# A change to a kernel

A Trainium2 kernel in Tile. Each change is traced through the code before it is run; then its result is given, and at the end why.

## The inputs

From the reference program:

~~~python
D_MODEL = 2048
BATCH = 1
SEQ = 256
DEPTH = 2
MIX_WIDTH = D_MODEL
HY_WIDTH = MIX_WIDTH // 2
HY_ORDER = 2
HY_DIRS = 2
HY_EMB = 33
HY_BANDS = (HY_EMB - 1) // 2
HY_FFN = 64
HY_RATE_MIN = 3.07
HY_RATE_MAX = 15.35
SHORT_CONV = 3
GLA_WIDTH = MIX_WIDTH - HY_WIDTH
GLA_HEADS = 4
GLA_DK = GLA_WIDTH // (2 * GLA_HEADS)
GLA_DV = GLA_WIDTH // GLA_HEADS
GLA_RANK = 16
GLA_TAU = 16.0
GLA_CHUNK = 64
RW_HEAD = 64
RW_HEADS = D_MODEL // RW_HEAD
RW_DECAY_LORA = 96
RW_ICLR_LORA = 96
RW_GATE_LORA = 256
RW_LOG_DECAY_MAX = 0.606531
RW_GN_EPS = 64e-5
D_FF = 4 * D_MODEL
NORM_EPS = 1e-6
N_EVEN = (DEPTH + 1) // 2
N_ODD = DEPTH // 2
PROJ_SPLITS = (3 * HY_WIDTH, GLA_HEADS * GLA_DK, GLA_HEADS * GLA_DK, GLA_WIDTH, GLA_WIDTH, GLA_RANK, GLA_RANK)
IN_WIDTH = sum(PROJ_SPLITS)
kernel_name = 'hybrid_hyena_gla_rwkv7_encoder'
_first_inputs = setup_inputs
~~~

The reference program's inputs, by name, type and shape:

~~~text
x: float32 [1, 256, 2048]
c: float32 [1, 2048]
mix_norm_g: float32 [1, 2048]
mix_ada_w: float32 [1, 2048, 6144]
mix_ada_b: float32 [1, 6144]
ab_w_in: float32 [1, 2048, 6176]
ab_w_out: float32 [1, 2048, 2048]
hy_conv_w: float32 [1, 3, 3072]
hy_conv_b: float32 [1, 3072]
hy_ffn_w1: float32 [1, 33, 64]
hy_ffn_b1: float32 [1, 64]
hy_freq1: float32 [1, 64]
hy_ffn_w2: float32 [1, 64, 64]
hy_ffn_b2: float32 [1, 64]
hy_freq2: float32 [1, 64]
hy_ffn_w3: float32 [1, 64, 4096]
hy_decay: float32 [1, 4096]
hy_skip: float32 [1, 2, 1024]
gla_up: float32 [1, 2, 16, 512]
gla_up_b: float32 [1, 2, 512]
gla_norm_g: float32 [1, 1024]
tm_norm_g: float32 [1, 2048]
tm_ada_w: float32 [1, 2048, 6144]
tm_ada_b: float32 [1, 6144]
rw_mu: float32 [1, 6, 2048]
rw_w_r: float32 [1, 2048, 2048]
rw_w_k: float32 [1, 2048, 2048]
rw_w_v: float32 [1, 2048, 2048]
rw_w0: float32 [1, 2, 2048]
rw_w1: float32 [1, 2, 2048, 96]
rw_w2: float32 [1, 2, 96, 2048]
rw_a0: float32 [1, 2, 2048]
rw_a1: float32 [1, 2, 2048, 96]
rw_a2: float32 [1, 2, 96, 2048]
rw_g1: float32 [1, 2048, 256]
rw_g2: float32 [1, 256, 2048]
rw_k_k: float32 [1, 2048]
rw_k_a: float32 [1, 2048]
rw_r_k: float32 [1, 32, 64]
rw_gn_g: float32 [1, 2048]
rw_gn_b: float32 [1, 2048]
rw_w_o: float32 [1, 2048, 2048]
ffn_norm_g: float32 [2, 2048]
ffn_ada_w: float32 [2, 2048, 6144]
ffn_ada_b: float32 [2, 6144]
ffn_w1: float32 [2, 2048, 8192]
ffn_w2: float32 [2, 8192, 2048]
final_norm_g: float32 [2048]
~~~

## The kernel

This version passes the check below. Parts that the changes do not touch are left out, as marked.

~~~python
import math
from contextlib import ExitStack
import numpy as np
import concourse.bass as bass
from concourse import mybir
F32 = mybir.dt.float32
F32R = mybir.dt.float32r
AF = mybir.ActivationFunctionType
ALU = mybir.AluOpType
AX = mybir.AxisListType
PSUM = bass.MemoryType.PSUM
P = 128
T = 256
D = 2048
KT = D // P
NB = 512
KG = 4
FF = 8192
EPS = 1e-6
SUBS = ("mix", "f0", "tm", "f1")
FP, FX = 1, 8
ADA = (("mix", 0), ("mix", 1), ("mix", 2), ("f0", 0), ("f0", 1), ("tm", 0), ("tm", 1), ("f0", 2), ("f1", 0), ("f1", 1), ("tm", 2), ("f1", 2))
RATE = {"mix": 5.0, "f0": 2.2, "tm": 2.0, "f1": 2.0}
BG, IV, CH = 8, 12, 7
def _weight_blocks(w):
    k, n = w.shape
    return w.reshape(k // (KG * P), KG, P, n // NB, NB).transpose(3, 0, 2, 1, 4)
def _cols(v):
    return np.asarray(v).reshape(-1, P).T
class _Pack:
    def __init__(self):
        self.parts, self.at, self.n = [], {}, 0
    def add(self, name, a):
        full = np.zeros((P, a.shape[1]), np.float32)
        full[: a.shape[0]] = a
        self.parts.append(full)
        self.at[name] = (self.n, a.shape[1])
        self.n += a.shape[1]
    def array(self):
        return np.concatenate(self.parts, axis=1)
def _hyena_constants():
# ... lines 42 to 46 left out
    f = np.concatenate([co, si], axis=1)
    kim = f[:, T : T + P].copy()
    kre = f[:, :P].copy()
    kre[:, 0] = alt
    f[:, T] = alt
    g = np.concatenate([co.T, si.T], axis=0) * (2.0 / (2 * T))
    g[0] = 1.0 / (2 * T)
    g[T] = alt / (2 * T)
    tiles = lambda a: np.concatenate(np.split(a, a.shape[0] // P, axis=0), axis=1).astype(np.float32)
    tl = np.linspace(0.0, 1.0, T, dtype=np.float32)
    w = ((2.0 * math.pi / T) * np.arange(T, dtype=np.float32)).astype(np.float32)
    bands = np.linspace(1e-4, 15, 16, dtype=np.float32)
    a = (bands[:, None] * w[None, :]).astype(np.float32).astype(np.float64)
    z = np.concatenate([tl[None, :], np.cos(a), -np.sin(a)], axis=0).astype(np.float32)
    return {"F": tiles(f), "G": tiles(g), "Fim0": tiles(kim), "Fa0": tiles(kre), "zT": z, "nt": -_cols(tl)}
def _block_tri(c, strict, rev):
    i = np.arange(P)
    same = (i[:, None] // c) == (i[None, :] // c)
    d = i[None, :] - i[:, None]
    if rev:
        d = -d
    return (same & (d > 0 if strict else d >= 0)).astype(np.float32)
def _gla_constants():
    o = {}
    for d in range(2):
        m = _block_tri(64, False, d == 1)
        o[f"tri{d}"] = m / 16.0
        o[f"gm{d}"] = m
    return o
# ... lines 76 to 146 left out
    rk = _Pack()
# ... lines 148 to 155 left out
    lo = np.concatenate([l1[0], l1[1], l2[0], l2[1], np.asarray(i["rw_g1"])[0]], axis=1)
# ... lines 157 to 178 left out
class Build:
    def __init__(self, ctx, tc, A, out, at, stages=None, dbg=None):
        self.ctx, self.tc, self.nc, self.A, self.out, self.at = ctx, tc, tc.nc, A, out, at
        self.stages = stages or SUBS + ("final",)
        self.dbg = dbg or {}
        self.n = 0
        self.label = "io"
    def name(self, s="t"):
        self.n += 1
        return f"{self.label}_{s}_{self.n}"
    def t(self, pool, shape, tag, bufs=None, dt=F32):
        return pool.tile(list(shape), dt, name=self.name(tag), tag=tag, bufs=bufs)
    def pool(self, ctx, name, bufs=1, **kw):
        return ctx.enter_context(self.tc.tile_pool(name=name, bufs=bufs, **kw))
    def dump(self, key, ap):
        if key in self.dbg:
            self.nc.sync.dma_start(self.dbg[key], ap)
# ... lines 196 to 198 left out
        self.wp = self.pool(ctx, "wp", bufs=3)
# ... lines 200 to 207 left out
        self.mm = self.pool(ctx, "mm", bufs=4, space=PSUM)
        self.ps = self.pool(ctx, "ps", bufs=4, space=PSUM)
# ... lines 210 to 224 left out
        self.ada_done, self.ada_out, self.ahead = {}, {}, None
# ... lines 226 to 240 left out
    def load_x(self):
        self.open_x(self.A["x"].rearrange("(j p) d -> p j d", p=P))
        self.ssq = self.t(self.small, [P, 2, 4], "ssq")
        for j in range(2):
            for b in range(4):
                self.square_sum(j, b)
    def open_work(self):
        self.hp = self.pool(self.wstack, self.name("hp"), bufs=4, reuse_waits="tile")
        self.ws = self.pool(self.wstack, self.name("ws"), bufs=3, reuse_waits="tile")
    def open_x(self, src):
        self.x = self.t(self.pool(self.xstack, self.name("xp"), side="right", reuse_waits="tile"), [P, 2, D], "x")
        self.nc.scalar.dma_start(self.x, src)
    def v(self, name):
        o, n = self.at[name]
        return self.pv[:, o : o + n]
    def ada_all(self):
        units = [(s, third, b, g) for s, third in self.queue for b in range(4) for g in range(KT // KG)]
        if ("mix", 1) in self.queue:
            n = 8 * KT // KG
            units[:n] = sorted(units[:n], key=lambda u: u[2])
        def load(s, third, b, g):
            w = self.t(self.wp, [P, KG, NB], "w")
            self.nc.sync.dma_start(w, self.A["ada_" + s][4 * third + b, g])
            return w
        nxt = load(*units[0]) if units else None
# ... lines 266 to 270 left out
    def bg(self, n=1):
        for _ in range(n):
            if self.ahead not in (None, self.label) or next(self.gen, None) is None:
                return False
        return True
    def bg_gen(self, n):
        for _ in range(n):
            if self.bg():
                yield 1
    def need(self, s, third, b=3):
        while self.ada_done.get((s, third), -1) < b:
            self.bg()
        return self.ada_out[(s, third)]
# ... lines 284 to 320 left out
    def square_sum(self, j, b):
        junk = self.t(self.tmp, [P, NB], "u")
        self.nc.scalar.activation(junk, self.x[:, j, b * NB : (b + 1) * NB], AF.Square, accum_out=self.ssq[:, j, b : b + 1])
    def rstd(self, total, n, eps, shape):
        nc = self.nc
        v = self.t(self.small, shape, "rv")
# ... lines 327 to 336 left out
    def row_rstd(self):
        nc = self.nc
        tot = self.t(self.small, [P, 2], "tot")
        nc.vector.tensor_reduce(tot, self.ssq, AX.X, ALU.add)
        return self.rstd(tot, D, EPS, [P, 2])
    def norm_t(self, s, split=True):
        h, step = self.norm_steps(s, split)
        for b in range(4):
            step(b)
        return (lambda k: [a[:, k % 8, :] for a in h[k // 8]]) if split else h
    def norm_steps(self, s, split=True):
        nc = self.nc
        r = self.row_rstd()
# ... lines 350 to 356 left out
        def step(b):
            sh, gs = self.need(s, 0, b), self.need(s, 1, b)
            for k2 in range(2 * b, 2 * b + 2):
                pt = self.t(self.ps, [P, 2, T], "ps")
                for q in range(2):
                    k = 2 * k2 + q
                    for j in range(2):
                        nc.tensor.matmul(pt[:, q, j * P : (j + 1) * P], lhsT=self.x[:, j, k * P : (k + 1) * P], rhs=dg[:, j, :], start=True, stop=True)
                if not split:
                    for q in range(2):
                        k = 2 * k2 + q
                        o = h[k // 8][:, k % 8, :]
                        if q == 0:
                            nc.scalar.activation(o, pt[:, q, :], AF.Identity, bias=sh[:, k : k + 1], scale=gs[:, k : k + 1])
                        else:
                            nc.vector.tensor_scalar(o, pt[:, q, :], gs[:, k : k + 1], sh[:, k : k + 1], ALU.mult, ALU.add)
                    continue
                u = self.t(self.tmp, [P, 2, T], "u")
                hi, lo = (a[:, 2 * k2 % 8 : 2 * k2 % 8 + 2, :] for a in h[k2 // 4])
                for q in range(2):
                    k = 2 * k2 + q
                    nc.scalar.activation(hi[:, q, :], pt[:, q, :], AF.Identity, bias=sh[:, k : k + 1], scale=gs[:, k : k + 1])
                    nc.vector.tensor_scalar(u[:, q, :], pt[:, q, :], gs[:, k : k + 1], sh[:, k : k + 1], ALU.mult, ALU.add)
                nc.gpsimd.tensor_tensor(lo, u, hi, ALU.subtract)
        return h, step
    def split(self, a, hi, lo, eng=None):
        self.nc.scalar.copy(hi, a)
        (eng or self.nc.vector).tensor_tensor(lo, a, hi, ALU.subtract)
    def parts(self, w, nj=2):
        n = w.shape[1]
        for i in range(0, n, n // 2):
            a = w[:, i : i + n // 2]
            wh, wl = [self.t(self.ws, [P, n // 2, w.shape[2]], t, dt=F32R) for t in ("wh", "wl")]
            self.nsplit += 1
            self.split(a, wh, wl, self.nc.gpsimd if self.nsplit % 8 in self.pool_share else None)
            for j in range(n // 2):
                yield i + j, wh[:, j, :], wl[:, j, :]
    def load(self, name, n, g, pools):
        p = pools[self.n % len(pools)]
        w = self.t(p, [P, KG, NB], "w")
        self.nc.sync.dma_start(w, self.A[name][n, g])
        self.due += self.rate
        while self.due >= 1.0:
            self.due -= 1.0
            self.bg()
        return w
    def prod(self, out, l, r, start, stop):
        mm = self.nc.tensor.matmul
        mm(out, lhsT=l[0], rhs=r[0], start=start, stop=False)
        mm(out, lhsT=l[0], rhs=r[1], start=False, stop=False)
        mm(out, lhsT=l[1], rhs=r[0], start=False, stop=stop)
    def feat_steps(self, name, n, act, pools):
        pt = [self.t(self.mm, [P, 2, T], "mm") for _ in range(2)]
        def step(g):
            w = self.load(name, n, g, pools)
            for j, wh, wl in self.parts(w):
                k = g * KG + j
                for q in range(4):
                    c = slice(q * P, (q + 1) * P)
                    self.prod(pt[q // 2][:, q % 2, :], (wh[:, c], wl[:, c]), act(k), k == 0 and q % 2 == 0, k == KT - 1 and q % 2 == 1)
        return pt, step
    def feat_block(self, name, n, act, pools):
        pt, step = self.feat_steps(name, n, act, pools)
        for g in range(KT // KG):
            step(g)
        return pt
    def tok_block(self, name, n, ks, act, pools):
        pt = [self.t(self.mm, [P, NB], "mm") for _ in range(2)]
        for g in range(ks[0] // KG, ks[1] // KG):
            w = self.load(name, n, g, pools)
            for j, wh, wl in self.parts(w):
                k = g * KG + j
                hi, lo = act(k)
                for m in range(2):
                    c = slice(m * P, (m + 1) * P)
                    self.prod(pt[m], (hi[:, c], lo[:, c]), (wh, wl), k == ks[0], k == ks[1] - 1)
        return pt
    def residual(self, s, n, pt, last=True):
        nc = self.nc
        gate = self.need(s, 2)
        sl = slice(n * NB, (n + 1) * NB)
        if n == 0 and last:
            self.ssq = self.t(self.small, [P, 2, 4], "ssq")
        for m in range(2):
            u = self.t(self.tmp, [P, NB], "u")
            nc.vector.tensor_tensor(u, pt[m], gate[:, sl], ALU.mult)
            nc.vector.tensor_tensor(self.x[:, m, sl], self.x[:, m, sl], u, ALU.add)
            if last:
                self.square_sum(m, n)
    def hc(self, name):
        o, n = self.at["hc"][name]
        return self.hcv[:, o : o + n]
    def sine(self, ps, b, f):
        nc = self.nc
        pool = self.tmp
        y = self.t(pool, [64, T], "u")
        nc.vector.tensor_scalar(y, ps, self.hc(b)[:64], self.hc(f)[:64], ALU.add, ALU.mult)
        n = self.t(pool, [64, T], "u")
        magic = 12582912.0
# ... lines 456 to 465 left out
    def filters(self, bp, spec):
        nc, A = self.nc, self.A
        ps = self.t(self.ps, [64, T], "ps")
        nc.tensor.matmul(ps, lhsT=self.hc("hy_w1")[:33], rhs=self.hc("zT")[:33], start=True, stop=True)
        f = self.sine(ps, "hy_ffn_b1", "hy_freq1")
        ps = self.t(self.ps, [64, T], "ps")
        nc.tensor.matmul(ps, lhsT=self.hc("hy_w2")[:64], rhs=f, start=True, stop=True)
        f = self.sine(ps, "hy_ffn_b2", "hy_freq2")
        F, Fi, Fa = self.hc("F"), self.hc("Fim0"), self.hc("Fa0")
        yield 1
# ... lines 476 to 523 left out
    def spectral(self, bp, src, k, cb):
        nc = self.nc
        F = self.hc("F")
# ... lines 527 to 546 left out
    def short_conv(self, bp, pt, n):
        nc = self.nc
        u = self.t(bp, [P, 4, T], "b")
        for q in range(4):
            c = n * 4 + q
            w = [self.v(f"cw{j}")[:, c : c + 1] for j in range(3)]
            src = pt[q // 2][:, q % 2, :]
            nc.scalar.activation(u[:, q, :], src, AF.Identity, bias=self.v("cb")[:, c : c + 1], scale=w[1])
            nc.vector.scalar_tensor_tensor(u[:, q, 1:], src[:, : T - 1], w[0], u[:, q, 1:], ALU.mult, ALU.add)
            nc.vector.scalar_tensor_tensor(u[:, q, : T - 1], src[:, 1:], w[2], u[:, q, : T - 1], ALU.mult, ALU.add)
        return u
    def to_time(self, bp, u):
        nc = self.nc
        o = self.t(bp, [P, 2, NB], "b")
        for tt in range(2):
            pt = self.t(self.ps, [P, NB], "ps")
            for q in range(4):
                nc.tensor.transpose(pt[:, q * P : (q + 1) * P], u[:, q, tt * P : (tt + 1) * P], self.ident)
            nc.scalar.copy(o[:, tt, :], pt)
        return o
    def spectrum(self, spec, o):
        while len(spec) <= o:
            next(self.fil, None)
        return spec[o]
    def hyena(self, bp, yp, spec, lhs, cb, first):
        nc = self.nc
        G = self.hc("G")
# ... lines 574 to 594 left out
    def gla(self, bp, yp, lhs):
        nc, A = self.nc, self.A
        H = 4
# ... lines 598 to 602 left out
        for k, wh, wl in self.parts(wlr):
# ... lines 604 to 667 left out
        S = {}
# ... lines 669 to 684 left out
        G = [self.t(bp, [P, 1024], "b") for _ in range(2)]
# ... lines 686 to 718 left out
        for k2 in range(4):
# ... lines 720 to 726 left out
    def mix(self):
        nc = self.nc
        with ExitStack() as st:
# ... lines 730 to 737 left out
            self.fil = self.filters(bp, spec)
            h, norm = self.norm_steps("mix")
            lhs = lambda k: [a[:, k % 8, :] for a in h[k // 8]]
            self.rate = 0.0
            sw = st.enter_context(ExitStack())
            wq = self.pool(sw, "wq")
            first = [self.feat_steps("w_in", n, lhs, [wq]) for n in (0, 2)]
            for b in range(4):
                while self.ada_done.get(("mix", 1), -1) < b:
                    next(self.fil, None)
                    self.bg(n=6)
                norm(b)
                self.bg(n=2)
                first[0][1](b)
                self.bg(n=2)
                first[1][1](b)
            self.rate = RATE["mix"]
            sw.close()
            self.xstack.close()
            yp = self.pool(st, "yp", bufs=4, reuse_waits="tile")
            y = [self.hyena(bp, yp, spec, lhs, cb, first) for cb in range(2)]
            y += self.gla(bp, yp, lhs)
            yh = [[self.t(self.hp, [P, KT // 2, T], "h", dt=F32R) for _ in range(2)] for _ in range(2)]
            for i in range(4):
                if "y" in self.dbg:
                    nc.sync.dma_start(self.dbg["y"][:, 4 * i : 4 * i + 4, :], y[i])
                for q in range(0, 4, 2):
                    c = slice(i % 2 * 4 + q, i % 2 * 4 + q + 2)
                    self.split(y[i][:, q : q + 2, :], *(a[:, c, :] for a in yh[i // 2]))
            yl = lambda k: [a[:, k % 8, :] for a in yh[k // 8]]
        self.open_x(self.A["x"].rearrange("(j p) d -> p j d", p=P))
        for n in range(4):
            pt = self.tok_block("w_out", n, (0, KT), yl, [self.wp])
            self.residual("mix", n, pt)
    def rc(self, name):
        for pack, t in self.rcv.items():
            if name in self.at[pack]:
                o, n = self.at[pack][name]
                return t[:, o : o + n]
    def pt(self, shape):
        self.npt += 1
        return self.t(self.ps, shape, "ps") if self.npt % 2 else self.t(self.mm, shape, "mm")
    def weave(self, *streams):
        live = [[0.0, g, n] for g, n in streams if g is not None]
        while live:
            s = min(live, key=lambda s: (s[0] + 0.5) / s[2])
            s[0] += 1
            if next(s[1], None) is None:
                live.remove(s)
    def take(self, gen, n):
        for _ in range(n):
            if gen is not None and next(gen, None) is not None:
                yield 1
    def inv_sqrt(self, v, pool, tag, bufs=None):
        nc = self.nc
        r, q = (self.t(pool, list(v.shape), tag, bufs=bufs) for _ in range(2))
        nc.scalar.activation(r, v, AF.Ln)
        nc.scalar.activation(r, r, AF.Exp, scale=-0.5)
        nc.vector.scalar_tensor_tensor(q, r, -0.5, r, ALU.mult, ALU.mult)
        nc.vector.tensor_tensor(q, q, v, ALU.mult)
        return r, q
    def mixed(self, h, xx, j, k, o):
        self.nc.vector.scalar_tensor_tensor(o, xx[k // 8][:, k % 8, :], self.v(f"mu{j}")[:, k : k + 1], h[k // 8][:, k % 8, :], ALU.mult, ALU.add)
    def open_linear(self, st, bufs):
        self.ws = self.pool(st, self.name("ws"), bufs=bufs, reuse_waits="tile")
        self.xt = self.pool(st, self.name("xt"), bufs=bufs, reuse_waits="tile")
    def rwkv_linear(self, name, n, j, out):
        nc = self.nc
        xd = self.xd[j]
        def ahead(i):
            u = self.t(self.xt, [P, 2, T], "xu", bufs=2)
            nc.sync.dma_start(u, xd[:, 2 * i : 2 * i + 2, :])
            x = [self.t(self.xt, [P, 2, T], t, dt=F32R) for t in ("xh", "xl")]
            self.split(u, *x, nc.gpsimd)
            if i % 2 == 0:
                ahead.w = self.load(name, n, i // 2, [self.wp])
            w = [self.t(self.ws, [P, 2, NB], t, dt=F32R) for t in ("wh", "wl")]
            self.split(ahead.w[:, 2 * (i % 2) : 2 * (i % 2) + 2], *w, self.lo_eng)
            return x, w
        pt = [self.t(self.mm, [P, 2, T], "mm") for _ in range(2)]
        nxt = ahead(0)
        yield 1
        for i in range(KT // 2):
            x, w = nxt
            if i < KT // 2 - 1:
                nxt = ahead(i + 1)
            for k2 in range(2):
                k = 2 * i + k2
                for q in range(4):
                    c = slice(q * P, (q + 1) * P)
                    self.prod(pt[q // 2][:, q % 2, :], [a[:, k2, c] for a in w], [a[:, k2, :] for a in x], k == 0 and q % 2 == 0, k == KT - 1 and q % 2 == 1)
                yield 1
        out = out()
        for q in range(2):
            nc.scalar.copy(out[:, 2 * q : 2 * q + 2, :], pt[q])
    def rwkv(self):
        nc, A, tc = self.nc, self.A, self.tc
        self.wstack.close()
        xs = tc.dram_tile([P, 2, D], F32, name="x_spill")
        self.xd = {j: tc.dram_tile([P, KT, T], F32, name=f"mix{j}") for j in (0, 2, 3)}
        yd = tc.dram_tile([P, KT, T], F32, name="y_spill")
        self.ab = [tc.dram_tile([P, 2304], F32, name=f"ab{p}") for p in range(16)]
        self.nd = [tc.dram_tile([P, 2, 1024], F32, name=f"nd{b}") for b in range(4)]
        self.rx = [tc.dram_tile([4, 32, 1024], F32, name=f"rx{b}") for b in range(4)]
        self.rt = [tc.dram_tile([4, 32, 1024], F32, name=f"rt{b}") for b in range(4)]
        self.npt, self.lo_eng = 0, nc.vector
        with ExitStack() as st:
            kp = self.pool(st, "kp", reuse_waits="tile")
            self.hg = self.t(kp, [P, 2, T], "hg")
            self.pc = self.t(kp, [P, 16, 2, 4], "pc")
            self.ksc = self.t(kp, [P, 2, KT], "ksc")
            nc.vector.tensor_scalar(self.ksc[:, 0, :], self.v("ka"), 0.5, None, ALU.mult)
            nc.vector.tensor_scalar(self.ksc[:, 1, :], self.v("ka"), -0.5, 1.0, ALU.mult, ALU.add)
            vp = self.pool(st, "vp", reuse_waits="tile")
            vt = {}
            def values(n, pool):
                def tiles():
                    vt[n] = self.t(pool, [P, 4, T], "v")
                    return vt[n]
                yield from self.rwkv_linear("rw_v", n, 3, tiles)
            st1 = st.enter_context(ExitStack())
            self.open_linear(st1, 3)
            rk = self.pool(st1, "rk", reuse_waits="tile")
            self.rcv = {}
            for n, pool in (("rc", kp), ("rc1", rk)):
                self.rcv[n] = self.t(pool, [P, A[n].shape[1]], n)
                nc.scalar.dma_start(self.rcv[n], A[n])
            self.hw = self.t(rk, [97, 2, T], "hw")
            self.ha = self.t(rk, [97, 2, T], "ha")
            def mains(n):
                k, r = (self.t(rk, [P, 4, T], t, bufs=2) for t in ("k", "r"))
                yield from self.rwkv_linear("rw_k", n, 2, lambda: k)
                mains.keys = self.norm_keys(rk, n, k)
                mains.out = r, k
                yield from self.rwkv_linear("rw_r", n, 0, lambda: r)
            with ExitStack() as st2:
                self.hp = self.pool(st2, "hp", bufs=4, reuse_waits="tile")
                h = self.norm_t("tm", False)
                nc.scalar.dma_start(xs, self.x)
                self.xstack.close()
                xx = [self.t(self.hp, [P, 8, T], "h") for _ in range(2)]
                for i in range(2):
                    a, o = h[i], xx[i]
                    nc.gpsimd.tensor_tensor(o[:, :, 1 : T - 1], a[:, :, : T - 2], a[:, :, 2:], ALU.add)
                    nc.gpsimd.tensor_copy(o[:, :, 0], a[:, :, 1])
                    nc.gpsimd.tensor_copy(o[:, :, T - 1], a[:, :, T - 2])
                    nc.vector.scalar_tensor_tensor(o, o, 0.5, a, ALU.mult, ALU.subtract)
                self.rate = 0.0
                mixes = self.spill_mixes(h, xx)
                for _ in range(8):
                    next(mixes)
                self.weave((self.lora(h, xx), 16), (mixes, 16), (mains(0), 34))
            self.ep = self.pool(st, "ep", side="right", reuse_waits="tile")
            with st1:
                p1 = self.pool(st1, "p1", reuse_waits="tile")
                for n in range(4):
                    (r, k), (kk, kh) = mains.out, mains.keys
                    up = [None, None]
                    def lane(o):
                        for i in range(2):
                            p = 4 * n + 2 * i + o
                            if o == 0:
                                up[i] = self.t(p1, [97, 4, T], "up", bufs=2)
                                nc.sync.dma_start(up[i], A["rw_up"][p // 2])
                            c = p % 4
                            yield from self.rwkv_keys(p1, p, r[:, c, :], k[:, c, :], kk[:, c, :], kh[:, c, :], up[i][:, :, o * P : (o + 1) * P])
                    def late():
                        for _ in range(3):
                            yield 1
                        yield from lane(1)
                    self.weave((mains(n + 1) if n < 3 else values(0, vp), 34 if n < 3 else 17), (lane(0), 21), (late(), 24), (self.invert(n - 1) if n else None, 34))
            with ExitStack() as st1:
                self.open_linear(st1, 2)
                p2 = self.pool(st1, "p2", reuse_waits="tile")
                tc.keep_in_program_order(nc.scalar.preload_act_table_set("natural_log_exp_and_others"))
                inv = self.invert(3)
                Z = [self.pair_load(p2, p) for p in range(2)]
                main = values(1, p2)
                self.weave((self.pair_prep(p2, Z[0], vt[0][:, 0, :]), 12), (self.take(main, 4), 4))
                chains = {}
                for p in range(18):
                    if p % 4 == 0 and p:
                        main = values(p // 4 + 1, (vp, p2)[(p // 4 + 1) % 2]) if p < 12 else None
                    if p % 4 == 3 and main is not None:
                        self.weave((main, 9))
                        main = None
                    if p < 16:
                        chains[p] = self.pair_chain(p2, Z[p])
                    nx = None
                    if p < 15:
                        nx = self.pair_prep(p2, Z[p + 1], vt[(p + 1) // 4][:, (p + 1) % 4, :])
                    if p < 14:
                        Z.append(self.pair_load(p2, p + 2))
                    self.weave(
                        (chains[p - 1], 6) if 0 < p < 17 else (None, 1),
                        (self.take(chains[p], CH), CH) if p < 16 else (None, 1),
                        (nx, 12),
                        (self.pair_tail(p2, Z[p - 2], yd) if p > 1 else None, 8),
                        (self.take(main, 5) if main is not None else None, 5),
                        (self.take(inv, IV), IV) if p * IV < 34 else (self.bg_gen(BG), BG),
                    )
        self.open_x(xs)
        self.open_work()
        yh = [[self.t(self.hp, [P, 8, T], "h", dt=F32R) for _ in range(2)] for _ in range(2)]
        for k in range(0, KT, 2):
            u = self.t(self.tmp, [P, 2, T], "u")
            nc.scalar.dma_start(u, yd[:, k : k + 2, :])
            self.split(u, *(a[:, k % 8 : k % 8 + 2, :] for a in yh[k // 8]))
            if "y" in self.dbg:
                nc.sync.dma_start(self.dbg["y"][:, k : k + 2, :], u)
        yl = lambda k: [a[:, k % 8, :] for a in yh[k // 8]]
        for n in range(4):
            pt = self.tok_block("rw_o", n, (0, KT), yl, [self.wp])
            self.residual("tm", n, pt)
    def spill_mixes(self, h, xx):
        for j in (2, 0, 3):
            for k in range(0, KT, 2):
                u = self.t(self.tmp, [P, 2, T], "u")
                for q in range(2):
                    self.mixed(h, xx, j, k + q, u[:, q, :])
                self.nc.sync.dma_start(self.xd[j][:, k : k + 2, :], u)
                yield 1
    def lora(self, h, xx):
        nc, A = self.nc, self.A
        acc = [self.t(self.ps, [P, 2, T], "ps") for _ in range(3)]
        for k in range(KT):
            if k % 2 == 0:
                w = self.t(self.wp, [P, 2, 640], "w")
                nc.sync.dma_start(w, A["rw_lo"][k // 2])
            for n, j in enumerate((1, 4, 5)):
                m = 96 if n < 2 else P
                z = self.t(self.tmp, [P, T], "u")
                self.mixed(h, xx, j, k, z)
                for d in range(2):
                    c0 = n * 192 + d * m
                    nc.tensor.matmul(acc[n][:m, d, :], lhsT=w[:, k % 2, c0 : c0 + m], rhs=z, start=k == 0 and d == 0, stop=k == KT - 1 and d == 1)
            yield 1
        hw, ha, hg = self.hw, self.ha, self.hg
        nc.vector.memset(hw[96:97], 1.0)
        nc.vector.memset(ha[96:97], 1.0)
        nc.scalar.activation(hw[:96], acc[0][:96], AF.Tanh)
        nc.scalar.copy(ha[:96], acc[1][:96])
        nc.scalar.activation(hg, acc[2], AF.Tanh, scale=0.5)
        nc.gpsimd.tensor_scalar(hg, hg, 0.5, 0.5, ALU.mult, ALU.add)
    def norm_keys(self, rp, n, k):
        nc = self.nc
        V = nc.vector
        col = lambda i: self.v("kk")[:, 4 * n + i : 4 * n + i + 1]
        ss = self.t(rp, [P, 4, T], "kk", bufs=2)
        for q in range(2):
            sq = self.t(self.tmp, [P, 2, T], "u")
            for i in range(2):
                nc.scalar.activation(sq[:, i, :], k[:, 2 * q + i, :], AF.Square, scale=col(2 * q + i))
            pt = self.pt([P, 2, T])
            nc.tensor.matmul(pt, lhsT=self.rc("bo"), rhs=sq, start=True, stop=True)
            V.tensor_scalar(ss[:, 2 * q : 2 * q + 2, :], pt, 1e-24, None, ALU.max)
        r, q = self.inv_sqrt(ss, rp, "rn", 4)
        V.scalar_tensor_tensor(r, q, 1.5, r, ALU.add, ALU.mult)
        for i in range(4):
            V.scalar_tensor_tensor(ss[:, i, :], k[:, i, :], col(i), r[:, i, :], ALU.mult, ALU.mult)
        nc.gpsimd.tensor_scalar(q, ss, 0.5, None, ALU.mult)
        return ss, q
    def rwkv_keys(self, rp, p, r, k, kk, kh, up):
        nc, A = self.nc, self.A
        V, Gp, S, PE = nc.vector, nc.gpsimd, nc.scalar, nc.tensor
# ... lines 1003 to 1006 left out
        kr = self.t(rp, [P, T], "kr", bufs=2)
        Gp.tensor_tensor(kr, k, r, ALU.mult)
        S.activation(kr, kr, AF.Copy, scale=self.v("rw_r_k")[:, p : p + 1])
# ... lines 1010 to 1063 left out
        pt = self.pt([P, T])
        PE.matmul(pt, lhsT=self.rc("bo"), rhs=kr, start=True, stop=True)
# ... lines 1066 to 1068 left out
        yield 1
    def invert(self, b):
        nc, V = self.nc, self.nc.vector
        nd = self.nd[b]
        e = self.t(self.ep, [P, 32, 32], "E")
        for d in range(2):
            for quad in range(4):
                src = bass.AP(tensor=nd.tensor, offset=nd.offset + 32 * quad * 2048 + 1024 * d + 32 * (quad % 2), ap=[[64, 16], [2048, 32], [1, 32]])
                nc.sync.dma_start(e[64 * d + 16 * quad : 64 * d + 16 * quad + 16], src)
        t = self.t(self.ep, [P, 32, 32], "T")
        nc.gpsimd.memset(t, 0.0)
        nc.gpsimd.memset(t.rearrange("p i j -> p (i j)")[:, ::33], 1.0)
        yield 1
        for k in range(31):
            n, m = 31 - k, k + 1
            z = self.t(self.ep, [P, 256], "z", bufs=2)[:, : n * m].rearrange("p (i j) -> p i j", i=n)
            V.tensor_tensor(z, e[:, k + 1 :, k : k + 1].to_broadcast([P, n, m]), t[:, k : k + 1, :m].to_broadcast([P, n, m]), ALU.mult)
            V.tensor_tensor(t[:, k + 1 :, :m], t[:, k + 1 :, :m], z, ALU.subtract)
            yield 1
        tr = self.t(self.ep, [P, 32, 32], "E")
        nc.scalar.copy(tr, t.rearrange("p i j -> p j i"))
        for d in range(2):
            ps = slice(64 * d, 64 * d + 64)
            for dst, src in ((self.rt[b], t if d == 0 else tr), (self.rx[b], tr if d == 0 else t)):
                dst = bass.AP(tensor=dst.tensor, offset=dst.offset + 4096 * d, ap=[[8192, 16], [1024, 4], [1, 1024]])
                nc.sync.dma_start(dst, src[ps].rearrange("p i j -> p (i j)"))
        yield 1
    def pair_load(self, rp, p):
        nc = self.nc
        b, pb = p // 4, p % 4
        z = {"p": p}
        z["ar"] = ar = self.t(rp, [P, 2, 2, T], "ar", bufs=2)
        z["bk"] = bk = self.t(rp, [P, 2, 4, P], "bk", bufs=2)
        ab = self.ab[p][:, :2048].rearrange("p (d n) -> p d n", d=2)
        nc.sync.dma_start(bk.rearrange("p d c n -> p d (c n)"), ab[:, :, 512:])
        nc.sync.dma_start(ar.rearrange("p d a t -> p d (a t)"), ab[:, :, :512])
        z["N"] = N = self.t(rp, [P, 2, 4, 64], "N", bufs=2)
        nc.sync.dma_start(N.rearrange("p d n j -> p d (n j)"), self.nd[b][:, :, 256 * pb : 256 * pb + 256])
        z["X"] = X = self.t(rp, [P, 8, 64], "X", bufs=4)
        z["T"] = Tt = self.t(rp, [P, 4, 32], "T", bufs=2)
        nc.gpsimd.memset(X, 0.0)
        for quad in range(4):
            rows, h = slice(32 * quad, 32 * quad + 32), quad % 2
            o = 32768 * quad + 8192 * pb
            rx, rt = self.rx[b], self.rt[b]
            nc.sync.dma_start(X[rows, :, 32 * h : 32 * h + 32], bass.AP(tensor=rx.tensor, offset=rx.offset + o, ap=[[32, 32], [1024, 8], [1, 32]]))
            nc.sync.dma_start(Tt[rows], bass.AP(tensor=rt.tensor, offset=rt.offset + o + 4096 * h, ap=[[32, 32], [1024, 4], [1, 32]]))
        return z
    def pair_prep(self, rp, z, v):
# ... lines 1118 to 1124 left out
        vp = self.pt([P, 4, P])
# ... lines 1126 to 1129 left out
        for d in range(2):
            Q = self.t(rp, [P, 4, 2, 64], "Q", bufs=6)
# ... lines 1132 to 1183 left out
    def pair_chain(self, rp, z):
# ... lines 1185 to 1236 left out
        for d in range(2):
# ... lines 1238 to 1250 left out
            yield 1
    def pair_tail(self, rp, z, yd):
        nc = self.nc
        V, Gp, S, PE = nc.vector, nc.gpsimd, nc.scalar, nc.tensor
        p, o, bon = z["p"], z["o"], z["bon"]
        col = lambda n: self.v(n)[:, p : p + 1]
        pt = self.pt([P, T])
        PE.matmul(pt, lhsT=self.rc("bo"), rhs=o, start=True, stop=True)
        Gp.tensor_tensor(bon, bon, z["v"], ALU.mult)
        yield 1
        V.scalar_tensor_tensor(o, pt, -1.0 / 64.0, o, ALU.mult, ALU.add)
        sq = self.t(rp, [P, T], "gn", bufs=4)
        S.activation(sq, o, AF.Square)
        yield 1
        pt = self.pt([P, T])
        PE.matmul(pt, lhsT=self.rc("bo"), rhs=sq, start=True, stop=True)
        yield 1
        va = self.t(rp, [P, T], "gn", bufs=4)
        V.tensor_scalar(va, pt, 1.0 / 64.0, 64e-5, ALU.mult, ALU.add)
        rs, q = self.inv_sqrt(va, rp, "gn", 4)
        yield 1
        V.scalar_tensor_tensor(rs, q, 1.5, rs, ALU.add, ALU.mult)
        V.tensor_tensor(o, o, rs, ALU.mult)
        S.activation(o, o, AF.Identity, scale=col("rw_gn_g"), bias=col("rw_gn_b"))
        yield 1
        Gp.tensor_tensor(o, o, bon, ALU.add)
        pt = self.pt([P, T])
        for j in range(2):
            PE.matmul(pt, lhsT=z["g2"][:, j, :], rhs=self.hg[:, j, :], start=j == 0, stop=j == 1)
        yield 1
        V.tensor_tensor(o, o, pt, ALU.mult)
        nc.sync.dma_start(yd[:, p, :], o)
# ... lines 1283 to 1321 left out
def kernel(**inputs):
    import concourse.bacc as bacc
    import concourse.tile as tile
    from concourse.bass_utils import run_bass_kernel_spmd
    arrays, at = layout(inputs)
    nc = bacc.Bacc("TRN2", target_bir_lowering=False, num_devices=1)
    A = {n: nc.dram_tensor(f"in_{n}", a.shape, mybir.dt.from_np(a.dtype), kind="ExternalInput").ap() for n, a in arrays.items()}
    out = nc.dram_tensor("out", (T, D), F32, kind="ExternalOutput").ap()
    with tile.TileContext(nc) as tc, ExitStack() as ctx:
        Build(ctx, tc, A, out, at).run()
    r = run_bass_kernel_spmd(nc, [{f"in_{n}": a for n, a in arrays.items()}], core_ids=[0])
    return r.results[0]["out"].reshape(1, T, D)
~~~

## The check

Each version is built for the chip and then run in the instruction-level simulator with its race detector on. The run must end, and the outputs must be finite and agree with the reference within bounds. A version can fail by a data race, a semaphore race, a deadlock, NaN or inf, wrong values, a read of memory that it has not written, or a refusal by the build. The simulator fills memory that was never written with NaN and refuses most reads of bytes that still belong to an earlier tile. Tile gives a tile its slot at its first write; tiles of one tag take their slots in the order in which the code first writes them, while other ready work may be reordered; a deadlock over slots is found when the kernel is built.

## Change 1, to the kernel above

~~~diff
--- before.py
+++ after.py
@@ -21,7 +21,7 @@
 FP, FX = 1, 8
 ADA = (("mix", 0), ("mix", 1), ("mix", 2), ("f0", 0), ("f0", 1), ("tm", 0), ("tm", 1), ("f0", 2), ("f1", 0), ("f1", 1), ("tm", 2), ("f1", 2))
 RATE = {"mix": 5.0, "f0": 2.2, "tm": 2.0, "f1": 2.0}
-BG, IV, CH = 8, 12, 7
+BG, IV, CH, MT, B0, M0, M1, WO, LD = 6, 12, 7, 6, 2, 4, 4, 15, 4
 def _weight_blocks(w):
     k, n = w.shape
     return w.reshape(k // (KG * P), KG, P, n // NB, NB).transpose(3, 0, 2, 1, 4)
@@ -420,8 +420,9 @@
         for g in range(KT // KG):
             step(g)
         return pt
-    def tok_block(self, name, n, ks, act, pools):
-        pt = [self.t(self.mm, [P, NB], "mm") for _ in range(2)]
+    def tok_block(self, name, n, ks, act, pools, pt=None, last=True):
+        first = pt is None
+        pt = pt or [self.t(self.mm, [P, NB], "mm") for _ in range(2)]
         for g in range(ks[0] // KG, ks[1] // KG):
             w = self.load(name, n, g, pools)
             for j, wh, wl in self.parts(w):
@@ -429,7 +430,7 @@
                 hi, lo = act(k)
                 for m in range(2):
                     c = slice(m * P, (m + 1) * P)
-                    self.prod(pt[m], (hi[:, c], lo[:, c]), (wh, wl), k == ks[0], k == ks[1] - 1)
+                    self.prod(pt[m], (hi[:, c], lo[:, c]), (wh, wl), first and k == ks[0], last and k == ks[1] - 1)
         return pt
     def residual(self, s, n, pt, last=True):
         nc = self.nc
@@ -801,35 +802,57 @@
     def open_linear(self, st, bufs):
         self.ws = self.pool(st, self.name("ws"), bufs=bufs, reuse_waits="tile")
         self.xt = self.pool(st, self.name("xt"), bufs=bufs, reuse_waits="tile")
-    def rwkv_linear(self, name, n, j, out):
-        nc = self.nc
-        xd = self.xd[j]
+    def stream(self, name, n, src, tiles):
+        nc = self.nc
+        w = [self.load(name, n, 0, [self.wp])]
         def ahead(i):
             u = self.t(self.xt, [P, 2, T], "xu", bufs=2)
-            nc.sync.dma_start(u, xd[:, 2 * i : 2 * i + 2, :])
+            nc.sync.dma_start(u, src[:, 2 * i : 2 * i + 2, :])
             x = [self.t(self.xt, [P, 2, T], t, dt=F32R) for t in ("xh", "xl")]
             self.split(u, *x, nc.gpsimd)
-            if i % 2 == 0:
-                ahead.w = self.load(name, n, i // 2, [self.wp])
-            w = [self.t(self.ws, [P, 2, NB], t, dt=F32R) for t in ("wh", "wl")]
-            self.split(ahead.w[:, 2 * (i % 2) : 2 * (i % 2) + 2], *w, self.lo_eng)
-            return x, w
+            if i % 2 == 1 and 2 * i + 2 < tiles:
+                w.append(self.load(name, n, i // 2 + 1, [self.wp]))
+            v = [self.t(self.ws, [P, 2, NB], t, dt=F32R) for t in ("wh", "wl")]
+            self.split(w[i // 2][:, 2 * (i % 2) : 2 * (i % 2) + 2], *v)
+            return x, v
+        nxt = ahead(0)
+        yield None
+        for i in range(tiles // 2):
+            x, v = nxt
+            if 2 * i + 2 < tiles:
+                nxt = ahead(i + 1)
+            for k in range(2):
+                yield 2 * i + k, [a[:, k, :] for a in x], [a[:, k, :] for a in v]
+    def rwkv_linear(self, name, n, j, out):
+        steps = self.stream(name, n, self.xd[j], KT)
+        yield next(steps)
         pt = [self.t(self.mm, [P, 2, T], "mm") for _ in range(2)]
-        nxt = ahead(0)
-        yield 1
-        for i in range(KT // 2):
-            x, w = nxt
-            if i < KT // 2 - 1:
-                nxt = ahead(i + 1)
-            for k2 in range(2):
-                k = 2 * i + k2
-                for q in range(4):
-                    c = slice(q * P, (q + 1) * P)
-                    self.prod(pt[q // 2][:, q % 2, :], [a[:, k2, c] for a in w], [a[:, k2, :] for a in x], k == 0 and q % 2 == 0, k == KT - 1 and q % 2 == 1)
-                yield 1
+        for k, x, w in steps:
+            for q in range(4):
+                c = slice(q * P, (q + 1) * P)
+                self.prod(pt[q // 2][:, q % 2, :], [a[:, c] for a in w], x, k == 0 and q % 2 == 0, k == KT - 1 and q % 2 == 1)
+            yield 1
         out = out()
         for q in range(2):
-            nc.scalar.copy(out[:, 2 * q : 2 * q + 2, :], pt[q])
+            self.nc.scalar.copy(out[:, 2 * q : 2 * q + 2, :], pt[q])
+        yield 1
+    def in_turn(self, gens, lead):
+        for i, g in enumerate(gens):
+            n = 18 if i == 0 else 17
+            for j in range(n):
+                if j == n - lead and i + 1 < len(gens):
+                    next(gens[i + 1])
+                next(g)
+                yield 1
+            next(g, None)
+    def rwkv_out(self, yd, pt, tiles):
+        steps = self.stream("rw_o", 0, yd, tiles)
+        yield next(steps)
+        pt += [self.t(self.mm, [P, NB], "mm") for _ in range(2)]
+        for k, y, w in steps:
+            for m in range(2):
+                self.prod(pt[m], [a[:, m * P : (m + 1) * P] for a in y], w, k == 0, False)
+            yield 1
     def rwkv(self):
         nc, A, tc = self.nc, self.A, self.tc
         self.wstack.close()
@@ -840,7 +863,7 @@
         self.nd = [tc.dram_tile([P, 2, 1024], F32, name=f"nd{b}") for b in range(4)]
         self.rx = [tc.dram_tile([4, 32, 1024], F32, name=f"rx{b}") for b in range(4)]
         self.rt = [tc.dram_tile([4, 32, 1024], F32, name=f"rt{b}") for b in range(4)]
-        self.npt, self.lo_eng = 0, nc.vector
+        self.npt = 0
         with ExitStack() as st:
             kp = self.pool(st, "kp", reuse_waits="tile")
             self.hg = self.t(kp, [P, 2, T], "hg")
@@ -864,12 +887,13 @@
                 nc.scalar.dma_start(self.rcv[n], A[n])
             self.hw = self.t(rk, [97, 2, T], "hw")
             self.ha = self.t(rk, [97, 2, T], "ha")
-            def mains(n):
+            def keys(n):
                 k, r = (self.t(rk, [P, 4, T], t, bufs=2) for t in ("k", "r"))
+                keys.out = r, k
                 yield from self.rwkv_linear("rw_k", n, 2, lambda: k)
-                mains.keys = self.norm_keys(rk, n, k)
-                mains.out = r, k
-                yield from self.rwkv_linear("rw_r", n, 0, lambda: r)
+                keys.norm = self.norm_keys(rk, n, k)
+            mains = [g for n in range(4) for g in (keys(n), self.rwkv_linear("rw_r", n, 0, lambda: keys.out[0]))]
+            mains = self.in_turn(mains + [values(0, vp)], LD)
             with ExitStack() as st2:
                 self.hp = self.pool(st2, "hp", bufs=4, reuse_waits="tile")
                 h = self.norm_t("tm", False)
@@ -886,12 +910,12 @@
                 mixes = self.spill_mixes(h, xx)
                 for _ in range(8):
                     next(mixes)
-                self.weave((self.lora(h, xx), 16), (mixes, 16), (mains(0), 34))
+                self.weave((self.lora(h, xx), 16), (mixes, 16), (self.take(mains, 35), 35))
             self.ep = self.pool(st, "ep", side="right", reuse_waits="tile")
             with st1:
                 p1 = self.pool(st1, "p1", reuse_waits="tile")
                 for n in range(4):
-                    (r, k), (kk, kh) = mains.out, mains.keys
+                    (r, k), (kk, kh) = keys.out, keys.norm
                     up = [None, None]
                     def lane(o):
                         for i in range(2):
@@ -905,7 +929,7 @@
                         for _ in range(3):
                             yield 1
                         yield from lane(1)
-                    self.weave((mains(n + 1) if n < 3 else values(0, vp), 34 if n < 3 else 17), (lane(0), 21), (late(), 24), (self.invert(n - 1) if n else None, 34))
+                    self.weave((self.take(mains, 34), 34 if n < 3 else 17), (lane(0), 21), (late(), 24), (self.invert(n - 1) if n else None, 34))
             with ExitStack() as st1:
                 self.open_linear(st1, 2)
                 p2 = self.pool(st1, "p2", reuse_waits="tile")
@@ -913,14 +937,17 @@
                 inv = self.invert(3)
                 Z = [self.pair_load(p2, p) for p in range(2)]
                 main = values(1, p2)
-                self.weave((self.pair_prep(p2, Z[0], vt[0][:, 0, :]), 12), (self.take(main, 4), 4))
-                chains = {}
+                for _ in self.take(main, M0):
+                    pass
+                self.weave((self.pair_prep(p2, Z[0], vt[0][:, 0, :]), 12), (self.take(main, M1), M1))
+                chains, pt0 = {}, []
                 for p in range(18):
-                    if p % 4 == 0 and p:
-                        main = values(p // 4 + 1, (vp, p2)[(p // 4 + 1) % 2]) if p < 12 else None
-                    if p % 4 == 3 and main is not None:
-                        self.weave((main, 9))
-                        main = None
+                    if p in (3, 7):
+                        main = values(p // 4 + 2, (vp, p2)[p // 4 % 2])
+                        next(main)
+                    if p == WO - 1:
+                        main = self.rwkv_out(yd, pt0, 12)
+                        next(main)
                     if p < 16:
                         chains[p] = self.pair_chain(p2, Z[p])
                     nx = None
@@ -933,8 +960,8 @@
                         (self.take(chains[p], CH), CH) if p < 16 else (None, 1),
                         (nx, 12),
                         (self.pair_tail(p2, Z[p - 2], yd) if p > 1 else None, 8),
-                        (self.take(main, 5) if main is not None else None, 5),
-                        (self.take(inv, IV), IV) if p * IV < 34 else (self.bg_gen(BG), BG),
+                        (self.take(main, MT), MT) if main is not None and p not in (3, 7, WO - 1) else (None, 1),
+                        (self.take(inv, IV), IV) if p * IV < 34 else (self.bg_gen(BG), BG) if p >= B0 else (None, 1),
                     )
         self.open_x(xs)
         self.open_work()
@@ -946,9 +973,12 @@
             if "y" in self.dbg:
                 nc.sync.dma_start(self.dbg["y"][:, k : k + 2, :], u)
         yl = lambda k: [a[:, k % 8, :] for a in yh[k // 8]]
-        for n in range(4):
-            pt = self.tok_block("rw_o", n, (0, KT), yl, [self.wp])
-            self.residual("tm", n, pt)
+        block = lambda n, ks, **kw: self.tok_block("rw_o", n, ks, yl, [self.wp], **kw)
+        pt1 = block(1, (0, 12), last=False)
+        self.residual("tm", 0, block(0, (12, KT), pt=pt0))
+        self.residual("tm", 1, block(1, (12, KT), pt=pt1))
+        for n in (2, 3):
+            self.residual("tm", n, block(n, (0, KT)))
     def spill_mixes(self, h, xx):
         for j in (2, 0, 3):
             for k in range(0, KT, 2):
~~~

### Trace

1. Inventory, in diff order.
   - Constants: BG 8→6; MT, B0, M0, M1, WO and LD are new.
   - `tok_block`: `pt` and `last` arguments; start/stop flags on "mm" PSUM tiles.
   - `stream`: weight load, `xu`/`xh`/`xl` and `wh`/`wl` tiles; yields `None` first, then `(k, x, v)`.
   - `rwkv_linear`: on top of `stream`, with an extra `yield 1` after the copy-out.
   - `in_turn`: runs generators in sequence, starting the next one `lead` steps early.
   - `rwkv_out`: accumulates block 0 of `rw_o` over 12 tiles of `yd`.
   - `self.lo_eng` dropped.
   - `mains` becomes `keys(n)` plus `rw_r` generators, with function attributes `keys.out` and `keys.norm`; tags "k" and "r", bufs=2.
   - Phase 1 loops: `take(mains, 35)`, then `take(mains, 34)`.
   - Phase 2 loop: `values` is started at p=3 and p=7, `rwkv_out` at p=14.
   - Tail: blocks 1 and 0 are split at tile 12.

2. `tok_block` flags. With `pt=None, last=True`, `first` is True and the flags are as before. For `pt1`, tiles 0..11 start the group and leave it open; the second call has first=False and stops at k=15. For `pt0`, `rwkv_out` sets start at k==0, stop False, and `block(0, (12, KT), pt=pt0)` finishes. Each [P, 512] fp32 tile is one full 2 KiB bank, so does another group's start clear its bits? The Trainium skill's PSUM page says the clear covers only the bank containing the output, and live tiles have their own banks. This closes. Live "mm" tiles at that point are pt0's 2 and pt1's 2, against bufs=4; they fit.

3. `stream` weight list. `w[0]` is loaded up front. `ahead(1)` appends w[1] (2*1+2=4 < 16) and uses w[0]; `ahead(2)` uses w[1]; `ahead(7)` has 16 < 16 false and uses w[3]. With tiles=12, `ahead(5)` appends nothing and uses w[2]. Indices hold on first, middle and last trips.

4. Does the leading `None` end a consumer early? `yield next(steps)` passes `None` on. `take` skips its own yield on `None` but keeps looping, and `in_turn` ignores the value and yields 1. At p=3, 7 and 14 the `None` is taken by a plain `next(main)`. No consumer stops on it.

5. Step counts. `rwkv_linear` yields 1 (None) + 16 + 1 = 18 times. In `in_turn` the first generator gets 18 calls; later ones get 1 early call plus 17. The copy-out happens in the last counted call, then `next(g, None)` runs the rest (`norm_keys` for a `keys`). So 18 + 17 = 35 yields cover keys(0) and rw_r(0), matching `take(mains, 35)`.

6. What is `keys.out` at those moments? The lines:
   `k, r = (self.t(rk, [P, 4, T], t, bufs=2) for t in ("k", "r"))`
   `keys.out = r, k`
   `yield from self.rwkv_linear("rw_k", n, 2, lambda: k)`
   The attribute is set on the first `next` of keys(n), before its product. By hand, with LD=4:
   - i=0 (keys(0)): out = (r0, k0). At j=14, rw_r(0) is started; it touches no attribute. At j=17 k0 is copied out; the following `next` sets `keys.norm` from k0.
   - i=1 (rw_r(0)), n=17: at j=13, `next(gens[2])` runs keys(1) to its first yield. It makes k1, r1 and sets keys.out = (r1, k1).
   - j=16: rw_r(0) calls `lambda: keys.out[0]`, which now gives r1. Block 0's r values are copied into r1, and r0 is never written.

7. Could something restore it before the reader? After the 35th yield the generator is suspended at i=1, j=16. The loop at n=0 runs `(r, k), (kk, kh) = keys.out, keys.norm`: r is r1 (by accident holding block 0's data), k is k1, and kk, kh are block 0's. No line assigns `keys.out` again before keys(2). Nothing restores it.

8. Is k1 written before it is read? Its only writer is the copy at the end of keys(1)'s `rwkv_linear`. In the n=0 weave, the first resumption of `mains` ends rw_r(0) and enters i=2, and the copy comes in its 17th call, about halfway through 34. `lane(0)`, weight 21, is entered in the first round. It calls `rwkv_keys` with `k[:, 0, :]`, whose printed line is `Gp.tensor_tensor(kr, k, r, ALU.mult)`. Lines 1003-1006 and 1010-1063 are left out. The lane's weight of 21 covers two pairs, and the first pair's first reads of `k` fall well ahead of the copy by the weights. `late()` also begins pair 1 after three steps, about an eighth of the way in. The k1 operand therefore has no earlier write in code order: Tile can draw no dependency from a write that comes later, and the tile gets its slot only at that first write.

9. Phase 2 on its own. `values(1)` gets 4+4 calls, then 6 each at p=0 and p=1, so vt[1] is ready when p=3 prepares pair 4. `values(2)` gets 1 at p=3, then 6 at p=4, 5, 6; its copy into `vp` is call 18, at p=6, after `pair_tail` of pair 3 at p=5 has used vt[0]. `values(3)` finishes at p=10, after pair 7's tail at p=9. These orders hold.

10. `rwkv_out`. Started at p=14, it reads `yd` tiles 0..11, and the tail of pair 11 was emitted at p=13. Its 12 product steps fit in 18 calls over p=15..17. With pt0 holding two "mm" banks, `self.pt` still has the other two. The DRAM write-to-read order follows tile tracking. Nothing fails here.

11. Weighing. The early start of keys(1) moves `keys.out` one block ahead, on every schedule. Block 0's pairs multiply by a k tile that nothing has written, so the expected first failure is the read of unwritten or unplaced memory. NaN or a build refusal is the alternative face of the same fault; wrong values in later blocks would come only after it.

Verdict before the run: it reads memory that it has not written, or goes out of bounds (chance of passing: 3 in 100).

### Result

The version read memory that it had not written, or went out of bounds.

~~~text
RuntimeError: Attempt to read data for sbuf tensor tm_k_1927_12824 (id: 1665) accessed memory that's potentially conflicting with
  - f0_hid_1312_8591 (line 190, 
~~~

## Trying a fix

Steps 6 to 8 found this: `tm_k_1927_12824` (id 1665) is a `k` tile that `keys.out` published before its copy-out, and the conflicting `f0_hid_1312_8591` ends a cut message. The pair can be published between its own key product and the `rw_r` copy-out.

~~~diff
--- before.py
+++ after.py
@@ -890,6 +890,6 @@
             def keys(n):
                 k, r = (self.t(rk, [P, 4, T], t, bufs=2) for t in ("k", "r"))
+                yield from self.rwkv_linear("rw_k", n, 2, lambda: k)
                 keys.out = r, k
-                yield from self.rwkv_linear("rw_k", n, 2, lambda: k)
                 keys.norm = self.norm_keys(rk, n, k)
             mains = [g for n in range(4) for g in (keys(n), self.rwkv_linear("rw_r", n, 0, lambda: keys.out[0]))]
~~~

`in_turn` resumes each `keys(n)` past its product before the main run of the matching `rw_r`, whose lambda then finds block n's `r`. Block n+1 publishes only in the next 34 steps, after loop n has unpacked its pair. Two slots per tag cover the current and next block. The early loads stay as they were and already passed the build. The risk left is a hidden fault in phase 2 or the split `rw_o` blocks, or a changed schedule; it looks small. Chance of passing: 90 in 100.

The patched version passed the check.

The run confirms that publishing the pair after the key product removes the read of unwritten memory and that nothing later in the program fails the check; the patched version was not run on a chip. The patch cures the fault: each block reads its own tiles, with no order added and nothing given up, early start included. Dropping the early start in `in_turn` would be another place, but it would lose the early loads.

## Why change 1 failed

The deciding rule is that a read traced before its only write has no writer to depend on, so what `keys.out` names at each reader decides which tile is read.

Before the change two things protected these lines. Each `rw_r` product ran inside its own `mains(n)` and took `r` from that call's local variable, and `mains.out` was set only after the key product, with no other block's generator started in between.

A chip would be harmed too (not run): it would multiply leftover bytes, and even a written tile would hold the wrong block's keys.

The trace in hindsight. Steps 6 to 8 decided it, and their counts of `in_turn` hold when recounted. Step 8 rested partly on left-out lines of `rwkv_keys`, so the first reading instruction stays likely. Step 2's bank count leaves out background work whose PSUM use is not printed. The failing run stopped before the code of steps 9 and 10; the patched version ran through it and passed, which agrees with their orders and with step 2, though no run tested them alone.

To carry over. When generators are started ahead of their turn, check every shared attribute that a generator sets in the steps it runs early: count the calls to that start and see whether a consumer of the previous block reads the attribute afterwards.
